# A change to a kernel

A Trainium2 kernel in raw Bass for eight cores. Each change is traced through the code before it is run; then its result is given, and at the end why.

## The inputs

From the reference program:

~~~python
D_MODEL = 1024
BATCH = 8
SEQ = 2048
DEPTH = 1
D_MIX = D_MODEL
N_DN_HEADS = 4
DN_HEAD_DIM = 128
D_DN = N_DN_HEADS * DN_HEAD_DIM
D_SC = D_MIX - D_DN
DN_CONV = 4
SC_CONV = 3
CHUNK = 64
D_FF = 4 * D_MODEL
EPS = 1e-6
D_IN = 4 * D_DN + 2 * N_DN_HEADS + 3 * D_SC
SPLIT_OFFSETS = (3 * D_DN, 4 * D_DN, 4 * D_DN + N_DN_HEADS, 4 * D_DN + 2 * N_DN_HEADS,
                 4 * D_DN + 2 * N_DN_HEADS + D_SC, 4 * D_DN + 2 * N_DN_HEADS + 2 * D_SC)
def setup_inputs(seed: int = 0) -> dict:
    key = jax.random.key(seed)
    ks = jax.random.split(key, 20)
    L, D = DEPTH, D_MODEL
    def nrm(k, shape, scale):
        return jax.random.normal(k, shape, jnp.float32) * scale
    def gain(k, shape):
        return 1.0 + 0.02 * jax.random.normal(k, shape, jnp.float32)
    dt = jnp.exp(jax.random.uniform(ks[9], (L, N_DN_HEADS), jnp.float32,
                                    float(np.log(1e-3)), float(np.log(1e-1))))
    return {
        "x": jax.random.normal(ks[0], (BATCH, SEQ, D), jnp.float32),
        "c": jax.random.normal(ks[1], (BATCH, D), jnp.float32),
        "w_ada": nrm(ks[2], (L, D, 6 * D), 0.5 * D ** -0.5),
        "b_ada": nrm(ks[3], (L, 6 * D), 0.01),
        "pre_mix_norm_w": gain(ks[4], (L, D)),
        "post_mix_norm_w": gain(ks[5], (L, D)),
        "w_in": nrm(ks[6], (L, D, D_IN), D ** -0.5),
        "dn_conv_w": nrm(ks[7], (L, DN_CONV, 3 * D_DN), DN_CONV ** -0.5),
        "dn_a_log": jnp.log(jax.random.uniform(ks[8], (L, N_DN_HEADS), jnp.float32, 1.0, 16.0)),
        "dn_dt_bias": dt + jnp.log(-jnp.expm1(-dt)),
        "dn_norm_w": gain(ks[10], (L, DN_HEAD_DIM)),
        "sc_conv_w": nrm(ks[11], (L, SC_CONV, D_SC), SC_CONV ** -0.5),
        "w_out": nrm(ks[12], (L, D_MIX, D), D_MIX ** -0.5),
        "pre_ffn_norm_w": gain(ks[13], (L, D)),
        "post_ffn_norm_w": gain(ks[14], (L, D)),
        "w_ff1": nrm(ks[15], (L, D, D_FF), D ** -0.5),
        "w_ff2": nrm(ks[16], (L, D_FF, D), D_FF ** -0.5),
    }
~~~

## The kernel

This version passes the check below. Parts that the changes do not touch are left out, as marked.

~~~python
import contextlib
import numpy as np
import ml_dtypes
import concourse.bass as bass
import concourse.mybir as mybir
from concourse.bass_utils import run_bass_kernel_spmd
F32 = mybir.dt.float32
BF16 = mybir.dt.bfloat16
ALU = mybir.AluOpType
AF = mybir.ActivationFunctionType
NCORES = 8
SEQ = 2048
D = 1024
DIN = 3592
NH = 4
DH = 128
DFF = 4096
EPS = 1e-6
NT = SEQ // 128
GT = 4
NGR = NT // GT
GTOK = GT * 128
NEG = -1e9
WIN_C0 = [0, 512, 1024, 1536, 2056, 2568, 3080]
WIN_Q, WIN_Z, WIN_B, WIN_C, WIN_H = 0, 3, 4, 5, 6
GATE_C0 = 2048
TB = 2
NG = NT // TB
NHS = 8
NBLK = NG * 4
NPRE = 4
NACC = 3
DN_STEPS = 25
def v4(ap):
    return ap.rearrange("p (h n) -> p h n", h=4)
def bc_inner(col4):
    return col4.unsqueeze(2).to_broadcast([128, 4, 128])
def bc_mid(m):
    return m.unsqueeze(1).to_broadcast([128, 4, 128])
class Ticks:
    def __init__(self):
        self.parts = [{}, {}, {}]
        self.now = 0
        self.small = set()
    def room(self, lag):
        while any(self.now + lag + d in self.small for d in (-1, 0, 1)):
            lag += 1
        self.small.add(self.now + lag)
        return lag
    def put(self, part, lag, step):
        self.parts[part].setdefault(self.now + lag, []).append(step)
    def listed(self):
        end = max(max(p) for p in self.parts if p) + 1
        return [s for n in range(end) for p in self.parts for s in p.get(n, [])]
def spread(items, a, b):
    return [(a + (b - a) * (i + 0.5) / len(items), it) for i, it in enumerate(items)]
def order_a():
    tk = Ticks()
    def half(kind, idx, part, second):
        tk.put(0, 0, (kind, idx, part, second))
        if not second:
            return
        if kind == "q":
            g, c = idx // 12, idx % 12
            tk.put(1, 0, ("q", idx, 0, 2))
            for j in range(3):
                tk.put(1, 1 + j, ("q", idx, 0, 3 + j))
            tk.put(1, 4, ("q", idx, 0, 6))
            tk.put(1, 5, ("q", idx, 0, 7))
            if c < 8 and c % 2 == 1:
                tk.put(1, 6, ("ssq", g * 4 + c // 2, 0, 0))
                tk.put(1, tk.room(7), ("ssq", g * 4 + c // 2, 0, 1))
            if c == 7:
                for k in range(3):
                    tk.put(1, 10 + k, ("gb", g, 0, k))
                lag = tk.room(13)
                for k in range(3):
                    tk.put(1, lag + k, ("gb", g, 0, 3 + k))
        elif kind == "z":
            tk.put(1, 0, ("z", idx, 0, 2))
            tk.put(1, 0, ("z", idx, 0, 3))
        elif kind == "sc":
            tk.put(1, 0, ("sc", idx, part, 2))
            if part == 1:
                for j in range(3):
                    tk.put(1, 1 + j, ("sc", idx, 1, 3 + j))
        elif kind == "op":
            tk.put(1, 0, ("op", idx, part, 2))
            tk.put(1, 1, ("op", idx, part, 3))
    def ln_group(g, at, gap):
        for p in range(2):
            t0 = g * GT + 2 * p
            base = at + p * 4 * gap
            for a in range(2):
                for k in range(3):
                    tk.put(1, base + a * gap + k, ("ln", t0 + a, 0, k))
            tk.put(1, base + 2 * gap + 2, ("ht", t0 // 2, 0, 0))
            tk.put(0, base + 2 * gap + 3, ("ht", t0 // 2, 0, 1))
    def place(t, k):
        if t == NT - 3:
            return t * DN_STEPS / 2.0 + k * 0.72
        if t == NT - 1:
            return t * DN_STEPS / 2.0 - 6.5 + k * 0.8
        return t * DN_STEPS / 2.0 + k
    delta = sorted([(place(t, k), t, k) for t in range(NT) for k in range(DN_STEPS)])
    ln_group(0, 0, 3)
    tk.now += 22
    at, ready, cur, since = 0, [], None, 0
    for r in range(NGR + 1):
        more = r < NGR
        tk.now += 1
        units = []
        if more:
            tk.put(0, 0, ("gates", r, 0, 0))
            tk.small.add(tk.now)
            units += spread([("q", r * 12 + c, 0) for c in range(12)], 0, 0.85)
        if r > 0:
            ss = []
            for i in range(4 * r - 4, 4 * r):
                ss += [("sc", i, 0), ("sc", i, 1), ("z", i, 0), ("sc", i, 2)]
            units += spread(ss, 0, 0.9)
        units = [it for _, it in sorted(units)]
        if r + 1 < NGR:
            ln_group(r + 1, 2, 6 if r > 0 else 3)
        ada = [("ada", j, 0, 0) for j in range(4, 12)] if r == 1 else []
        side = [[("lnb", t, 0, k)] for t in range(TB) for k in range(7)] if not more else []
        if side:
            side.append([("lnb", t, 0, 7) for t in range(TB)] + [("h2", 0, 0, 0)])
        n_dn = 0 if r == 0 else len([d for d in delta if d[0] < r * 50 or not more])
        n_tick = 2 * (len(units) + (8 if r > 1 else 2))
        start, t0 = at, tk.now
        while units or cur or at < n_dn or ada or side or (ready and not more):
            n = tk.now - t0
            if cur:
                half(*cur, 1)
                cur = None
            else:
                late = any(u[0] == "sc" for u in units)
                due = [x for x in ready if x[0] <= tk.now and not (x[1][1] // GT == r - 1 and (late or r == 1))]
                if due and (not units or since >= 3) and not any(tk.now + d in tk.small for d in range(3)):
                    cur, since = due[0][1], 0
                    ready.remove(due[0])
                elif units:
                    cur, since = units.pop(0), since + 1
                if cur:
                    half(*cur, 0)
            if ada and n % 7 == 4:
                tk.put(1, tk.room(0), ada.pop(0))
            if side and n >= 6 and not (units and side[0][0][1] > 0):
                for step in side.pop(0):
                    tk.put(1, 0, step)
            want = 2 * (n + 1) if not more else (n + 1) * (n_dn - start) // n_tick
            left = 2
            while at < n_dn and at - start < want and left > 0:
                _, t, k = delta[at]
                tk.put(2, 0, ("dn", t, 0, k))
                at += 1
                left -= 1
                if k == DN_STEPS - 1:
                    ready += [(tk.now + 3, ("op", t, nh)) for nh in range(2)]
            tk.now += 1
        if r == 0:
            tk.now += 8
    return tk.listed()
def order_b():
    out = []
    side_ln = [[("lnb", t, 0, k) for t in range(g * TB, g * TB + TB) for k in range(8)] + [("h2", g, 0, 0)] for g in range(NG)]
    out += [("ff1", 0, p, 0) for p in range(NHS // 2)]
    for b in range(NBLK):
        g = b // 4
        if b + 1 < NBLK:
            out += [("ff1", b + 1, p, 0) for p in range(NHS // 2)]
        for u in range(4):
            out.append(("ff2", b, u, 0))
            if b % 4 == 3 and u % 2 == 1:
                out += [("epi", g, u // 2, k) for k in range(5)]
            elif b % 4 < 3 and g + 1 < NG and not (b % 4 == 0 and u < 2):
                out += side_ln[g + 1][:2]
                side_ln[g + 1] = side_ln[g + 1][2:]
    assert not any(side_ln[1:])
    return out
OA = order_a()
OB = order_b()
RING = {}
for _s in OA:
    if (_s[0] in ("q", "z", "sc", "op") and _s[3] == 0) or _s[0] in ("gates", "ada") or (_s[0] == "ssq" and _s[3] == 1) or (_s[0] == "gb" and _s[3] == 3):
        RING[_s[:3]] = 4 + len(RING)
RING_USER = {n: key for key, n in RING.items()}
RING_DONE = {}
for _s in OA:
    if _s[:3] in RING and not (_s[0] in ("q", "z", "sc", "op") and _s[3] != 1) and not (_s[0] == "ssq" and _s[3] != 1) and not (_s[0] == "gb" and _s[3] != 3):
        RING_DONE[_s[:3]] = 5 + len(RING_DONE)
assert len(RING_DONE) == len(RING)
PRE_USE = {}
for _s in OA:
    if (_s[0] in ("q", "z") and _s[3] == 2) or (_s[0] == "sc" and _s[2:] == (0, 2)):
        PRE_USE[_s[:2]] = len(PRE_USE)
PRE_USER = {n: key for key, n in PRE_USE.items()}
ACC_USE = {}
for _s in OA:
    if (_s[0] == "q" and _s[3] == 2) or (_s[0] == "sc" and _s[2:] == (1, 3)):
        ACC_USE[_s[:2]] = len(ACC_USE)
ACC_USER = {n: key for key, n in ACC_USE.items()}
T0_USE = [(_s[0], _s[1]) for _s in OA if (_s[0] == "ht" and _s[3] == 0) or (_s[0] == "dn" and _s[3] == 24) or (_s[0] == "lnb" and _s[3] == 7 and _s[1] % 2 == 0)]
T1_USE = [(_s[0], _s[1]) for _s in OA if (_s[0] == "ht" and _s[3] == 0) or (_s[0] == "dn" and _s[3] == 2) or (_s[0] == "lnb" and _s[3] == 7 and _s[1] % 2 == 0)]
SM_AT = {}
for _s in OA:
    if _s[0] == "gates" or (_s[0] == "ssq" and _s[3] == 1) or (_s[0] == "gb" and _s[3] == 3):
        SM_AT[_s[:2]] = len(SM_AT) + 1
PE_MARKS = ["gr", "tr", "mk", "kk", "qk", "x0"]
for _k in range(1, 7):
    PE_MARKS += ["y%d" % _k] + (["x%d" % _k] if _k < 6 else []) + ["w%d" % _k]
PE_MARKS += ["s1", "pr", "o", "s3", "tro"]
ACT_MARKS = ["egr", "DT", "X0"]
for _k in range(1, 7):
    ACT_MARKS += (["X%d" % _k] if _k < 6 else []) + ["W%d" % _k]
ACT_MARKS += ["vn", "sq", "Sb", "oc"]
DVE_MARKS = ["vk", "qke", "BT", "att", "W0"] + ["Y%d" % _k for _k in range(1, 7)] + ["r", "S", "ov", "on", "onz"]
POOL_MARKS = ["grep", "dg", "pw"]
PE_AT = {m: i + 1 for i, m in enumerate(PE_MARKS)}
ACT_AT = {m: i + 1 for i, m in enumerate(ACT_MARKS)}
DVE_AT = {m: i + 1 for i, m in enumerate(DVE_MARKS)}
POOL_AT = {m: i + 1 for i, m in enumerate(POOL_MARKS)}
PD_FILLS = ["gr", "kk", "qk", "x0"]
for _k in range(1, 7):
    PD_FILLS += ["y%d" % _k] + (["x%d" % _k] if _k < 6 else []) + ["w%d" % _k]
PD_FILLS += ["s1", "pr", "o", "s3"]
PD_FREED = {"gr": ("act", "DT"), "kk": ("dve", "BT"), "qk": ("dve", "att"), "x0": ("act", "X0"),
            "s1": ("dve", "r"), "pr": ("act", "vn"), "o": ("dve", "on"), "s3": ("dve", "S")}
for _k in range(1, 7):
    PD_FREED.update({"y%d" % _k: ("dve", "Y%d" % _k), "x%d" % _k: ("act", "X%d" % _k), "w%d" % _k: ("act", "W%d" % _k)})
PD_NO = {m: i for i, m in enumerate(PD_FILLS)}
FF_AT = [("sc", NT - GT, 0, 2), ("z", NT - GT, 0, 2), [s for s in OA if s[0] == "sc" and s[2:] == (2, 2)][-1], ("dn", NT - 1, 0, 8)]
def build_program():
    nc = bass.Bass("TRN2", target_bir_lowering=False)
    def din(name, shape, dt=F32):
        return nc.dram_tensor(name, list(shape), dt, kind="ExternalInput").ap()
    x_d = din("x", [SEQ, D])
    ccol_d = din("ccol", [128, 8])
    wada_d = din("w_ada", [D, 6 * D]).rearrange("(kc p) n -> p kc n", p=128)
    badac_d = din("b_ada_col", [128, 6, 8])
    bada_d = din("b_ada", [6 * D])
    wprec_d = din("w_pre_col", [128, 8])
    wpreffnc_d = din("w_preffn_col", [128, 8])
    wpost_d = din("w_post", [D])
    wpostffn_d = din("w_postffn", [D])
    win_d = din("w_in", [D, DIN]).rearrange("(kc p) n -> p kc n", p=128)
    cw_d = din("dn_conv_col", [128, 12, 4])
    alog_d = din("dn_a_log", [NH])
    dtb_d = din("dn_dt_bias", [NH])
    nw_d = din("dn_norm_w", [DH]).rearrange("(p o) -> p o", o=1)
    scw_d = din("sc_conv_col", [128, 4, 3])
    wout_d = din("w_out", [D, D]).rearrange("(kc p) n -> p kc n", p=128)
    wff1_d = din("w_ff1", [D, DFF]).rearrange("(kc p) n -> p kc n", p=128)
    wff2_d = din("w_ff2", [DFF, D]).rearrange("(fc p) n -> p fc n", p=128)
    identb_d = din("ident_bf", [128, 128], BF16)
    tri_d = din("tri", [128, 128])
    masks_d = din("masks", [128, 8, 128], BF16)
    out_d = nc.dram_tensor("out", [SEQ, D], F32, kind="ExternalOutput").ap()
    st = contextlib.ExitStack()
    with st:
        TOTAL = 212736
        arena_t = st.enter_context(nc.sbuf_tensor("arena", [128, TOTAL // 2], BF16))
        class Arena:
            def __init__(self, base, size):
                self.base, self.size, self.cur = base, size, 0
            def alloc(self, nbytes, dt=BF16):
                nbytes = (nbytes + 15) // 16 * 16
                assert self.cur + nbytes <= self.size, (self.cur, nbytes, self.size)
                off = self.base + self.cur
                self.cur += nbytes
                ap = arena_t[:, off // 2:(off + nbytes) // 2]
                return ap.bitcast(F32) if dt == F32 else ap
        P_SZ, R1_SZ, R3_SZ, A_SZ = 16 * 1024, 64 * 1024, 34 * 1024, 64 * 1024
        BS_SZ = TOTAL - (P_SZ + R1_SZ + R3_SZ + A_SZ)
        R1_BASE, R3_BASE, A_BASE, BS_BASE = P_SZ, P_SZ + R1_SZ, P_SZ + R1_SZ + R3_SZ, P_SZ + R1_SZ + R3_SZ + A_SZ
        AP_ = Arena(0, P_SZ)
        R1 = arena_t[:, R1_BASE // 2:R3_BASE // 2]
        R3 = arena_t[:, R3_BASE // 2:A_BASE // 2]
        RA = arena_t[:, A_BASE // 2:BS_BASE // 2]
        WIN_BYTES = 8 * DIN * 2
        A1t = Arena(R1_BASE + WIN_BYTES, R1_SZ - WIN_BYTES)
        AA = Arena(A_BASE, A_SZ)
# ... lines 284 to 286 left out
        pbanks = [st.enter_context(nc.psum_tensor("pb%d" % i, [128, 512], F32)) for i in range(6)]
        pbanks = [t[:, :] for t in pbanks]
        ptbs = [st.enter_context(nc.psum_tensor("ptb%d" % i, [128, 1024], BF16)) for i in range(2)]
        ptbs = [t[:, :] for t in ptbs]
        PD = [pbanks[2:4], pbanks[4:6]]
# ... lines 292 to 326 left out
        hT3 = AA.alloc(8 * GTOK * 2).rearrange("p (k n) -> p k n", k=8)
        hTs = [ocatT[:, :, (g + 1) * GTOK:(g + 2) * GTOK] for g in range(NGR - 1)] + [hT3]
        wst2 = [hT3, wout_r[:, 4096:8192].rearrange("p (k n) -> p k n", k=8)]
        xin2 = wout_r[:, 2048:4096].bitcast(F32)
        PREB = (GTOK + 3) * 4
        PRE = [AA.alloc(PREB, F32) for _ in range(2)]
        ACC = [AA.alloc(GTOK * 4, F32) for _ in range(2)]
        late_r = AA.alloc(12 * GTOK * 2)
        qkvT.append(late_r.rearrange("p (c n) -> p c n", c=12))
        Sst = AA.alloc(2048, F32)
        XN = [ABt.alloc(2048) for _ in range(2)]
        xin = ABt.alloc(4096, F32)
        PRE.append(ABt.alloc(PREB, F32))
        PRE.append(A1t.alloc(PREB, F32))
        ACC.append(A1t.alloc(GTOK * 4, F32))
        SQ_r = A1t.alloc(2 * GTOK * 2)
        SQ = SQ_r.rearrange("p (c n) -> p c n", c=2)
        gx, ax, ss = A1t.alloc(128, F32), A1t.alloc(128, F32), A1t.alloc(128, F32)
        Lk, GG = A1t.alloc(64, F32), A1t.alloc(128, F32)
        class Group:
            def __init__(self):
                self.gl, self.vks = ABs.alloc(128, F32), ABs.alloc(128, F32)
                self.bd, self.egl, self.qeps = ABs.alloc(64, F32), ABs.alloc(64, F32), ABs.alloc(64, F32)
        GRP = [Group(), Group()]
        halo = ABs.alloc(12 * 3 * 4, F32).rearrange("p (c j) -> p c j", c=12)
        halo2 = ABs.alloc(4 * 2 * 4, F32).rearrange("p (c j) -> p c j", c=4)
        SCOL = [ABs.alloc(16, F32) for _ in range(4)]
        class Set:
            def __init__(self, ar, ay):
                self.grep = ar.alloc(2048, F32)
                gb = self.grep.bitcast(BF16)
                self.vn, self.X = gb[:, 0:512], gb[:, 512:1024]
                self.egr = self.r = ar.alloc(1024)
                self.DT = self.W = ar.alloc(1024)
# ... lines 361 to 367 left out
                self.oc = ABs.alloc(48, F32)
        set_base = A_BASE + AA.cur
        DNS = [Set(AA, AA), Set(AA, A1t)]
        XE = [late_r[:, i * 2048:(i + 1) * 2048].bitcast(F32) for i in range(3)]
        XE += [Arena(set_base + i * 4096, 4096).alloc(4096, F32) for i in range(5)]
        assert set_base + 5 * 4096 <= A_BASE + AA.cur
        def x_of(t):
            return XE[t] if t < 8 else xin2 if t in (9, 11) else xin
# ... lines 376 to 378 left out
        XB = [None, None, AB2.alloc(4096, F32), AB2.alloc(4096, F32)]
        hidT = [AB2.alloc(NHS * TB * 128 * 2).rearrange("p (k n) -> p k n", k=NHS) for _ in range(2)]
        XB[0], XB[1] = AB2.alloc(4096, F32), AB2.alloc(4096, F32)
        RT = [AB2.alloc(2048, F32) for _ in range(2)]
        BCL = [ABs.alloc(16, F32) for _ in range(2)]
        BCE = [ABs.alloc(16, F32) for _ in range(2)]
        XN2 = [SQ_r, ACC[2].bitcast(BF16), early.bitcast(BF16)]
        ETM = [crep_r.bitcast(F32), masks_r.bitcast(F32)]
        def xn2_of(t):
            return XN2[min(t, 2)]
        def sem(name):
            return st.enter_context(nc.semaphore(name))
# ... lines 391 to 451 left out
        ADA_POS = {0: 1, 1: 0, 3: 3, 4: 2}
        ADA_INC = {0: 1, 1: 2, 2: 2, 3: 1, 4: 2, 5: 2}
        ada_after = np.cumsum([ADA_INC[j // 2] for j in range(12)]).tolist()
        BST_USE = {j: i for i, j in enumerate([4, 5, 10, 11])}
        GBP, GBA = 11, 6
        def ring_done(kind, idx, part):
            return RING_DONE[(kind, idx, part)]
        def ring_bank(kind, idx, part):
            return pbanks[RING[(kind, idx, part)] % 2]
        def pre_of(kind, idx):
            return PRE[PRE_USE[(kind, idx)] % NPRE]
        def acc_of(kind, idx):
            return ACC[ACC_USE[(kind, idx)] % NACC]
        def mark(sems, table, size, t, m):
            return sems[t % 2], t // 2 * size + table[m]
        def pe_mark(t, m):
            return mark(d_pe, PE_AT, len(PE_MARKS), t, m)
        def act_mark(t, m):
            return mark(d_act, ACT_AT, len(ACT_MARKS), t, m)
        def dve_mark(t, m):
            return mark(d_dve, DVE_AT, len(DVE_MARKS), t, m)
        def pool_mark(t, m):
            return mark(d_pool, POOL_AT, len(POOL_MARKS), t, m)
        def set_bank(t, m):
            return PD[t % 2][(t // 2 * len(PD_FILLS) + PD_NO[m]) % 2]
        def x_landed(eng, t):
            if t < 8:
                eng.wait_ge(xe_in[t // 2], 32)
            elif t in (9, 11):
                eng.wait_ge(xin_in[1], 16 * (t // 2 - 3))
            else:
                eng.wait_ge(xin_in[0], 16 * (t // 2 - 3 if t < 12 else t - 9))
        def heads():
            return [slice(h * 128, (h + 1) * 128) for h in range(NH)]
# ... lines 486 to 498 left out
        def acc_free(eng, kind, idx):
            n = ACC_USE[(kind, idx)]
            if n < NACC:
                return
            was, j = ACC_USER[n - NACC]
            if was == "q":
                eng.wait_ge(qk_dve, j + 1)
            else:
                eng.wait_ge(sc_dve, j + 1)
        def old_group(eng, g, m):
            if g >= 2:
                for t in (4 * (g - 2) + 2, 4 * (g - 2) + 3):
                    eng.wait_ge(*dve_mark(t, m))
        def pe_program(pe):
            def fill(kind, idx, part):
                n = RING[(kind, idx, part)]
                if n - 2 < 4:
                    pe.wait_ge(ada_dve, ada_after[n - 2])
                    return pbanks[n % 2]
                was, j, at = RING_USER[n - 2]
                if was == "q":
                    pe.wait_ge(tap_act, j + 1)
                elif was == "z":
                    pe.wait_ge(zg_dve, j + 1)
                elif was == "sc":
                    pe.wait_ge((sc_act, sc_ch, sc_dve)[at], j + 1)
                elif was == "op":
                    pe.wait_ge(yo_dve, 2 * j + at + 1)
                elif was == "ada":
                    pe.wait_ge(ada_dve, ada_after[j])
                else:
                    pe.wait_ge(sm_act, SM_AT[(was, j)])
                return pbanks[n % 2]
            def ada(j, ps):
                stg = wst[j] if j < 4 else wst2[j % 2]
                if j < 4:
# ... lines 535 to 546 left out
            def t_free(uses, n, act_side):
                if n == 0:
                    return
                was, j = uses[n - 1]
                if was == "ht":
                    pe.wait_ge(hT_act if act_side else hT_dve, 4 * (j + 1))
                elif was == "dn":
                    pe.wait_ge(*(act_mark(j, "oc") if act_side else dve_mark(j, "vk")))
                else:
                    pe.wait_ge(h2_act if act_side else h2_dve, 4)
            def lnb(t):
                pe.wait_ge(lb_act, 2 * t + 2)
                if t >= 2:
                    pe.wait_ge(h2_act, 4 * (t // 2))
                    pe.wait_ge(h2_dve, 4 * (t // 2))
                elif t == 0:
                    t_free(T0_USE, T0_USE.index(("lnb", 0)), True)
                    t_free(T1_USE, T1_USE.index(("lnb", 0)), False)
                for kc in range(8):
                    at = (kc % 4) * 256 + t % 2 * 128
                    i = pe.transpose(ptbs[kc // 4][:, at:at + 128], xn2_of(t)[:, kc * 128:(kc + 1) * 128], ident)
                i.then_inc(lb_pe, 1)
            pe.wait_ge(cact_dve, 13)
            for j in range(4):
                if j >= 2:
                    pe.wait_ge(ada_dve, ada_after[j - 2])
                ada(j, pbanks[j % 2])
            for kind, idx, part, step in OA:
                if kind == "ht" and step == 0:
                    if idx == 0:
                        pe.wait_ge(const_in[0], 16)
                    pe.wait_ge(ln_act, 4 * idx + 4)
                    t_free(T0_USE, T0_USE.index(("ht", idx)), True)
                    t_free(T1_USE, T1_USE.index(("ht", idx)), False)
                    for a in range(2):
                        for kc in range(8):
                            at = (kc % 4) * 256 + a * 128
                            i = pe.transpose(ptbs[kc // 4][:, at:at + 128], XN[a][:, kc * 128:(kc + 1) * 128], ident)
                    i.then_inc(ht_pe, 1)
                elif kind == "gates":
# ... lines 587 to 590 left out
                    ps = fill(kind, idx, part)
                    for t in range(GT):
                        for kc in range(8):
                            i = pe.matmul(ps[:, t * 8:t * 8 + 8], lhsT=hTs[idx][:, kc, t * 128:(t + 1) * 128], rhs=wgate_s[:, kc, :], start=(kc == 0), stop=(kc == 7))
                    i.then_inc(ring_pe, 1)
                elif kind in ("q", "z", "sc") and step < 2:
                    if kind == "q":
                        g, c, sl = idx // 12, idx % 4, idx % 12 // 4
                    elif kind == "z":
                        g, c, sl = idx // GT, idx % GT, WIN_Z
                    else:
                        g, c, sl = idx // 4, idx % 4, (WIN_C, WIN_H, WIN_B)[part]
# ... lines 603 to 613 left out
                elif kind == "op" and step < 2:
                    if step == 0:
                        if idx == 0:
                            pe.wait_ge(wout_rdy, 2)
                        pe.wait_ge(*act_mark(idx, "oc"))
                        pe.wait_ge(sc_dve, 4 * (idx // GT + 1))
                        fill(kind, idx, part)
                    ps = ring_bank(kind, idx, part)
# ... lines 622 to 625 left out
                elif kind == "ssq" and step == 1:
                    pe.wait_ge(sq_dve, idx + 1)
                    ps = fill(kind, idx, part)
                    for j in range(2):
                        for t in range(GT):
                            i = pe.matmul(ps[:, j * 4 + t:j * 4 + t + 1], lhsT=SQ[:, j, t * 128:(t + 1) * 128], rhs=onesb[:, 0:1])
                    i.then_inc(ring_pe, 1)
                elif kind == "gb" and step == 3:
                    pe.wait_ge(gb_pool, GBP * idx + 7)
                    ps = fill(kind, idx, part)
                    g4 = GRP[idx % 2].gl.rearrange("p (t c) -> p t c", t=4)[:, :, 0:4]
                    pe.matmul(ps[:, 0:16], lhsT=tri, rhs=g4)
                    pe.matmul(ps[:, 16:32], lhsT=onesf, rhs=g4).then_inc(ring_pe, 1)
                elif kind == "ada":
                    ada(idx, fill(kind, idx, part))
                elif kind == "lnb" and step == 7:
                    lnb(idx)
                elif kind == "dn":
                    t, g = idx, idx // GT
                    B, inc = DNS[t % 2], d_pe[t % 2]
                    qkv = qkvT[g % 2]
                    cols = slice(t % GT * 128, (t % GT + 1) * 128)
                    def bank(m):
                        n = t // 2 * len(PD_FILLS) + PD_NO[m]
                        if n >= 2:
                            r0, was = divmod(n - 2, len(PD_FILLS))
                            eng, at = PD_FREED[PD_FILLS[was]]
                            pe.wait_ge(*(act_mark if eng == "act" else dve_mark)(2 * r0 + t % 2, at))
                        elif t < 2:
                            pe.wait_ge(ada_dve, ada_after[3])
                        return set_bank(t, m)
# ... lines 657 to 746 left out
            for kind, i0, i1, i2 in OB:
                if kind == "lnb" and i2 == 7:
                    lnb(i0)
                elif kind == "ff1":
# ... lines 751 to 758 left out
                    if n < 2:
                        pe.wait_ge(yo_dve, 2 * NT)
                    else:
                        pe.wait_ge(relu_act, n - 1)
# ... lines 763 to 788 left out
        def act_program(act):
# ... lines 790 to 793 left out
            def lnb(t, k):
                xb, xn2 = XB[t % 4], xn2_of(t)
                bc = BCL[t % 2]
                if k == 4:
                    act.wait_ge(lb_dve, 5 * t + 5)
                    act.activation(out=xn2, in_=xb, func=AF.Square, accum_out=bc[:, 2:3]).then_inc(lb_act, 1)
                elif k == 6:
                    act.wait_ge(lb_pool, 4 * t + 4)
                    act.activation(out=xn2, in_=xb, func=AF.Identity, scale=bc[:, 3:4]).then_inc(lb_act, 1)
            def h2(g):
                act.wait_ge(lb_pe, TB * (g + 1))
                for kc in range(4):
                    act.activation(out=yT[:, kc, g * 256:(g + 1) * 256], in_=ptbs[0][:, kc * 256:(kc + 1) * 256], func=AF.Identity,
                                   bias=modc[:, 3, kc:kc + 1], scale=modc[:, 2, kc:kc + 1]).then_inc(h2_act, 1)
            for kind, idx, part, step in OA:
# ... lines 809 to 847 left out
                elif kind == "ssq" and step == 1:
                    b = idx % 4
                    act.wait_ge(ring_pe, ring_done(kind, idx, part))
                    if idx >= 4:
                        act.wait_ge(gb_pool, GBP * (idx // 4 - 1) + 9)
                    act.copy(out=ss[:, b * 8:b * 8 + 8], in_=ring_bank(kind, idx, part)[:, 0:8]).then_inc(sm_act, 1)
                elif kind == "gb":
                    G = GRP[idx % 2]
                    if step == 1:
# ... lines 857 to 860 left out
                        act.wait_ge(sm_act, SM_AT[("ssq", 4 * idx + 3)])
                        act.activation(out=Lk.rearrange("p (t h) -> p t h", t=4), in_=ss[:, 16:32].rearrange("p (h t) -> p t h", t=4), func=AF.Ln, bias=EPS).then_inc(gb_act, 1)
                        act.wait_ge(gb_act, GBA * idx + 3)
                        old_group(act, idx, "ov")
# ... lines 865 to 955 left out
        def dve_program(dve):
# ... lines 957 to 972 left out
            dve.tensor_scalar(out=cwt, in0=cwt, scalar1=0.5, scalar2=None, op0=ALU.mult).then_inc(cact_dve, 1)
            def ada(j, ps):
                vec, half = j // 2, j % 2
                had = ada_after[j] - ADA_INC[vec]
                dve.wait_ge(ring_pe, j + 1 if j < 4 else ring_done("ada", j, 0))
                if vec in (2, 5):
                    Gs = (Gm if vec == 2 else Gf)[:, half * 512:(half + 1) * 512]
# ... lines 980 to 996 left out
            def lnb(t, k):
# ... lines 998 to 1004 left out
                elif k in (2, 3):
                    nh = k - 2
                    hs = slice(nh * 512, (nh + 1) * 512)
                    if nh == 0:
                        dve.wait_ge(lb_pool, 4 * t + 2)
                        if t == 1:
                            dve.wait_ge(sc_dve, 4 * NGR)
                        elif t >= 3:
                            dve.wait_ge(lb_pe, t)
# ... lines 1014 to 1020 left out
            def h2(g):
                dve.wait_ge(lb_pe, TB * (g + 1))
                for kc in range(4, 8):
                    dve.tensor_scalar(out=yT[:, kc, g * 256:(g + 1) * 256], in0=ptbs[1][:, (kc - 4) * 256:(kc - 3) * 256],
                                      scalar1=modc[:, 2, kc:kc + 1], scalar2=modc[:, 3, kc:kc + 1], op0=ALU.mult, op1=ALU.add).then_inc(h2_dve, 1)
            for j in range(4):
                ada(j, pbanks[j % 2])
            for kind, idx, part, step in OA:
                if kind == "ht" and step == 1:
                    g = idx // 2
# ... lines 1031 to 1077 left out
                            dve.tensor_tensor(out=pre[:, 3:3 + GTOK], in0=ring_bank("sc", idx, 1), in1=pre[:, 3:3 + GTOK], op=ALU.mult).then_inc(sc_ch, 1)
# ... lines 1079 to 1090 left out
                        dve.tensor_tensor(out=ocatT[:, 4 + c, g * GTOK:(g + 1) * GTOK], in0=ring_bank("sc", idx, 2), in1=acc_of("sc", idx), op=ALU.mult).then_inc(sc_dve, 1)
                elif kind == "op":
# ... lines 1093 to 1097 left out
                    elif step == 3:
                        u = 2 * idx + part
                        dve.wait_ge(yo_act, u + 1)
                        dve.tensor_copy(out=yT[:, part * 4:(part + 1) * 4, idx * 128:(idx + 1) * 128], in_=v4(ring_bank("op", idx, part))).then_inc(yo_dve, 1)
                elif kind == "ada":
                    ada(idx, ring_bank("ada", idx, 0))
                elif kind == "lnb":
                    lnb(idx, step)
                elif kind == "h2":
                    h2(idx)
                elif kind == "dn":
                    t, g = idx, idx // GT
                    B, G, inc = DNS[t % 2], GRP[g % 2], d_dve[t % 2]
                    qkv = qkvT[g % 2]
                    cols = slice(t % GT * 128, (t % GT + 1) * 128)
                    if step == 2:
                        dve.wait_ge(*pe_mark(t, "tr"))
                        dve.wait_ge(gb_act, GBA * (g + 1))
                        dve.tensor_tensor(out=B.vk.rearrange("p (c n) -> p c n", c=8), in0=ptbs[1].rearrange("p (c n) -> p c n", c=8),
                                          in1=G.vks[:, t % GT * 8:t % GT * 8 + 8].unsqueeze(2).to_broadcast([128, 8, 128]), op=ALU.mult).then_inc(inc, 1)
                    elif step == 3:
                        dve.wait_ge(*act_mark(t, "egr"))
# ... lines 1120 to 1143 left out
                    elif step == 21:
# ... lines 1145 to 1150 left out
                        for h, hs in enumerate(heads()):
                            c = t % GT * 4 + h
                            i = dve.scalar_tensor_tensor(out=Sst[:, hs], in0=Sst[:, hs], scalar=G.egl[:, c:c + 1], in1=set_bank(t, "s3")[:, hs], op0=ALU.mult, op1=ALU.add)
                        i.then_inc(inc, 1)
                    elif step == 22:
                        dve.wait_ge(*act_mark(t, "sq"))
                        dve.wait_ge(gb_pool, GBP * (g + 1))
                        dve.scalar_tensor_tensor(out=B.oc[:, 4:8], in0=B.oc[:, 0:4], scalar=1.0 / DH, in1=G.qeps[:, t % GT * 4:t % GT * 4 + 4], op0=ALU.mult, op1=ALU.add).then_inc(inc, 1)
                    elif step == 23:
                        dve.wait_ge(*pool_mark(t, "pw"))
# ... lines 1161 to 1193 left out
        def pool_program(pool):
# ... lines 1195 to 1216 left out
            def root(out, in_, scale, shift, done, before):
                pool.tensor_scalar(out=out, in0=in_, scalar1=scale, scalar2=shift, op0=ALU.mult, op1=ALU.add).then_inc(done, 1)
                pool.wait_ge(done, before + 1)
                pool.tensor_tensor(out=out, in0=out, in1=nhalf[:, 0:1], op=ALU.pow).then_inc(done, 1)
            def lnb(t, k):
                bc = BCL[t % 2]
                if k == 1:
                    pool.wait_ge(lb_dve, 5 * t + 1)
                    root(bc[:, 1:2], bc[:, 0:1], 1.0 / D, EPS, lb_pool, 4 * t)
                elif k == 5:
                    pool.wait_ge(lb_act, 2 * t + 1)
                    root(bc[:, 3:4], bc[:, 2:3], 1.0 / D, EPS, lb_pool, 4 * t + 2)
            def load_ff1(i):
                pool.dma_start(out=ff1_s[i], in_=wff1_d[:, :, i * 512:(i + 1) * 512]).then_inc(ff1_in[i], 16)
            def load_ff2(i):
                pool.dma_start(out=ff2_s[:, i * 4:(i + 1) * 4, :], in_=wff2_d[:, i * 4:(i + 1) * 4, :]).then_inc(ff2_in[i], 16)
            for kind, idx, part, step in OA:
# ... lines 1234 to 1252 left out
                    pool.tensor_copy(out=pre_of("sc", idx)[:, 1:3], in_=halo2[:, c, :]).then_inc(pre2_head, 1)
# ... lines 1254 to 1256 left out
                    pool.tensor_copy(out=halo2[:, idx % 4, :], in_=pre_of("sc", idx)[:, GTOK + 1:GTOK + 3]).then_inc(halo2_saved, 1)
                elif kind == "gb":
                    G = GRP[idx % 2]
# ... lines 1260 to 1262 left out
                    if step == 0:
# ... lines 1264 to 1269 left out
                        pool.wait_ge(gb_pool, g0 + 2)
                        pool.tensor_scalar(out=ax, in0=gx, scalar1=-1.0, scalar2=0.0, op0=ALU.mult, op1=ALU.max).then_inc(gb_pool, 1)
                        pool.wait_ge(gb_pool, g0 + 3)
                        pool.tensor_scalar(out=gx, in0=gx, scalar1=0.0, scalar2=None, op0=ALU.max).then_inc(gb_pool, 1)
                        pool.wait_ge(gb_pool, g0 + 4)
                        pool.tensor_tensor(out=ax, in0=ax, in1=gx, op=ALU.add).then_inc(gb_pool, 1)
                    elif step == 2:
# ... lines 1277 to 1282 left out
                        pool.wait_ge(sm_act, SM_AT[("ssq", 4 * idx + 3)])
                        pool.tensor_scalar(out=G.qeps.rearrange("p (t h) -> p t h", t=4), in0=ss[:, 0:16].rearrange("p (h t) -> p t h", t=4),
                                           scalar1=EPS * DH, scalar2=EPS * EPS * DH, op0=ALU.mult, op1=ALU.add).then_inc(gb_pool, 1)
                        pool.wait_ge(gb_act, GBA * idx + 4)
                        pool.wait_ge(gb_pool, g0 + 7)
                        pool.tensor_tensor(out=G.bd.rearrange("p (t h) -> p t h", t=4), in0=s8[:, :, 4:8], in1=Lk.rearrange("p (t h) -> p t h", t=4), op=ALU.subtract).then_inc(gb_pool, 1)
                    elif step == 4:
                        pool.wait_ge(sm_act, SM_AT[("gb", idx)])
                        pool.wait_ge(gb_pool, g0 + 9)
                        pool.tensor_tensor(out=G.bd, in0=G.bd, in1=GG[:, 0:16], op=ALU.subtract).then_inc(gb_pool, 1)
                        pool.wait_ge(gb_pool, g0 + 10)
                        pool.tensor_tensor(out=Lk, in0=G.bd, in1=GG[:, 16:32], op=ALU.add).then_inc(gb_pool, 1)
                elif kind == "ada":
                    if idx < 10:
                        pool.wait_ge(ring_pe, ring_done("ada", idx, 0))
                        pool.dma_start(out=wst2[idx % 2], in_=wada_d[:, :, (idx + 2) * 512:(idx + 3) * 512]).then_inc(wst2_in[idx % 2], 16)
                    elif idx == 11:
                        pool.wait_ge(ada_dve, ada_after[11])
                        pool.wait_ge(ln_act, 2 * 12)
                        for i in range(2):
                            pool.dma_start(out=wout_s[:, :, i * 512:(i + 1) * 512], in_=wout_d[:, :, i * 512:(i + 1) * 512]).then_inc(wout_in[i], 16)
                elif kind == "lnb":
                    lnb(idx, step)
                elif kind == "dn":
                    t, g = idx, idx // GT
                    B, G, inc = DNS[t % 2], GRP[g % 2], d_pool[t % 2]
                    if step == 0:
                        pool.wait_ge(gb_pool, GBP * g + 7)
                        if t >= 2:
                            pool.wait_ge(*pe_mark(t - 2, "s3"))
                        else:
                            pool.wait_ge(ln_act, 2 * 8)
                        pool.tensor_copy(out=v4(B.grep), in_=bc_inner(G.gl[:, t % GT * 8:t % GT * 8 + 4])).then_inc(inc, 1)
                    elif step == 4:
                        pool.wait_ge(*dve_mark(t, "BT"))
                        pool.affine_select(out=v4(B.BT), in_=v4(B.BT), pattern=[[0, 4], [1, 128]], compare_op=ALU.not_equal, fill=-1.0, base=0, channel_multiplier=-1).then_inc(inc, 1)
                    elif step == 22:
                        pool.wait_ge(*dve_mark(t, "ov"))
                        pool.tensor_tensor(out=B.oc[:, 8:12], in0=B.oc[:, 4:8], in1=nhalf, op=ALU.pow).then_inc(inc, 1)
                if (kind, idx, part, step) == FF_AT[0]:
                    pool.wait_ge(ring_pe, ring_done("q", 12 * NGR - 1, 0))
                    for i in range(3):
                        load_ff1(i)
                elif (kind, idx, part, step) == FF_AT[1]:
                    for t in range(NT - 8, NT - 4):
                        pool.wait_ge(*pe_mark(t, "qk"))
                        pool.wait_ge(*dve_mark(t, "qke"))
                    load_ff2(0)
                elif (kind, idx, part, step) == FF_AT[2]:
                    pool.wait_ge(sc_dve, 4 * NGR)
                    pool.wait_ge(zg_dve, NT)
                    pool.wait_ge(halo2_saved, 4 * NGR)
                    load_ff1(3)
                    load_ff2(1)
                    load_ff1(4)
                    load_ff1(5)
                    load_ff2(2)
                    load_ff1(6)
                elif (kind, idx, part, step) == FF_AT[3]:
                    for t in range(NT - 4, NT):
                        pool.wait_ge(*pe_mark(t, "qk"))
                        pool.wait_ge(*dve_mark(t, "qke"))
                    load_ff2(3)
            for t in (NT - 2, NT - 1):
                pool.wait_ge(*dve_mark(t, "onz"))
                pool.wait_ge(*act_mark(t, "oc"))
            pool.wait_ge(lb_pe, TB)
            load_ff1(7)
            for i in range(4, 8):
                load_ff2(i)
            for kind, i0, i1, i2 in OB:
                if kind == "lnb":
                    lnb(i0, i2)
                elif kind == "epi" and i2 == 2:
                    t = i0 * TB + i1
                    bc = BCE[t % 2]
                    pool.wait_ge(ep_dve, 5 * t + 1)
                    root(bc[:, 3:4], bc[:, 2:3], 1.0 / D, EPS, ep_pool, 2 * t)
        def sp_program(sp):
            loads = [(ident, identb_d), (tri, tri_d), (masks, masks_d), (nwc, nw_d), (dtb, dtb_d.partition_broadcast(128)),
                     (alog, alog_d.partition_broadcast(128)), (ccol, ccol_d), (cwt, cw_d), (scwt, scw_d), (badac, badac_d), (wnc[:, 0, :], wprec_d), (wnc[:, 1, :], wpreffnc_d)]
            def load_x(t, signal):
                sp.dma_start(out=x_of(t), in_=x_d[t * 128:(t + 1) * 128, :]).then_inc(signal, 16)
            for i in (6, 5, 9, 10, 11, 0):
                sp.dma_start(out=loads[i][0], in_=loads[i][1]).then_inc(const_in[i], 16)
            for t in range(4):
                load_x(t, xe_in[t // 2])
            for i in (7, 4, 1, 3, 8, 2):
                sp.dma_start(out=loads[i][0], in_=loads[i][1]).then_inc(const_in[i], 16)
            for t in range(4, 8):
                load_x(t, xe_in[t // 2])
            load_x(8, xin_in[0])
            load_x(9, xin_in[1])
            def load_b(j):
                vec, half = j // 2, j % 2
                cols = slice(half * 512, (half + 1) * 512)
                sp.dma_start(out=(Gm if vec == 2 else Gf)[:, cols], in_=bada_d[j * 512:(j + 1) * 512].partition_broadcast(128)).then_inc(bst_in[0], 16)
                sp.dma_start(out=bst, in_=(wpost_d if vec == 2 else wpostffn_d)[cols].partition_broadcast(128)).then_inc(bst_in[1], 16)
            for kind, idx, part, step in OA:
                if kind == "ln" and step == 0:
                    if idx == 3:
                        load_b(4)
                    if idx >= 10:
                        sp.wait_ge(ln_act, 2 * (idx if idx >= 13 else idx - 1))
                        load_x(idx, xin_in[1 if idx == 11 else 0])
                elif kind == "ada" and idx in (4, 5, 10):
                    sp.wait_ge(ada_dve, ada_after[idx])
                    load_b({4: 5, 5: 10, 10: 11}[idx])
            sp.wait_ge(ln_act, 2 * NT)
            sp.wait_ge(ht_pe, NT // 2)
            for t in range(4):
                if t == 2:
                    sp.wait_ge(ring_pe, ring_done("op", NT - 1, 1))
                sp.dma_start(out=XB[t], in_=x_d[t * 128:(t + 1) * 128, :]).then_inc(xb_in[t], 16)
            for t in range(NT):
                sp.wait_ge(ep_dve, 5 * (t + 1))
                sp.dma_start(out=out_d[t * 128:(t + 1) * 128, :], in_=XB[t % 4]).then_inc(out_done[t % 4], 16)
                if t + 4 < NT:
                    sp.wait_ge(out_done[t % 4], 16 * (t // 4 + 1))
                    sp.dma_start(out=XB[t % 4], in_=x_d[(t + 4) * 128:(t + 5) * 128, :]).then_inc(xb_in[t % 4], 16)
            for i in range(4):
                sp.wait_ge(out_done[i], 16 * (NT // 4))
        with nc.Block() as block:
            block.tensor(pe_program)
# ... lines 1407 to 1424 left out
def make_in_maps(x, c, w_ada, b_ada, pre_mix_norm_w, post_mix_norm_w, w_in, dn_conv_w, dn_a_log, dn_dt_bias,
# ... lines 1426 to 1442 left out
    for b in range(NCORES):
        m = dict(shared)
        m["x"] = x[b]
        m["ccol"] = f(c[b].reshape(8, 128).T)
        maps.append(m)
    return maps
def kernel(**inputs):
    nc = build_program()
    in_maps = make_in_maps(**inputs)
    res = run_bass_kernel_spmd(nc, in_maps, core_ids=list(range(NCORES)))
    return np.stack([np.asarray(r["out"], dtype=np.float32) for r in res.results], axis=0)
~~~

## The check

Each version is built for the chip and then run in the instruction-level simulator with its race detector on. The run must end, and the outputs must be finite and agree with the reference within bounds. A version can fail by a data race, a semaphore race, a deadlock, NaN or inf, wrong values, a read of memory that it has not written, or a refusal by the build. The simulator fills memory that was never written with NaN and refuses most reads of bytes that still belong to an earlier tile.

## Change 1, to the kernel above

~~~diff
--- before.py
+++ after.py
@@ -31,6 +31,8 @@
 NPRE = 4
 NACC = 3
 DN_STEPS = 25
+GATE_STEP = 23
+START = 0.6
 def v4(ap):
     return ap.rearrange("p (h n) -> p h n", h=4)
 def bc_inner(col4):
@@ -56,6 +58,7 @@
     return [(a + (b - a) * (i + 0.5) / len(items), it) for i, it in enumerate(items)]
 def order_a():
     tk = Ticks()
+    group_at, gate_at, conv_at = {}, {}, {}
     def half(kind, idx, part, second):
         tk.put(0, 0, (kind, idx, part, second))
         if not second:
@@ -67,6 +70,7 @@
                 tk.put(1, 1 + j, ("q", idx, 0, 3 + j))
             tk.put(1, 4, ("q", idx, 0, 6))
             tk.put(1, 5, ("q", idx, 0, 7))
+            group_at[g] = max(group_at.get(g, 0), tk.now + 5)
             if c < 8 and c % 2 == 1:
                 tk.put(1, 6, ("ssq", g * 4 + c // 2, 0, 0))
                 tk.put(1, tk.room(7), ("ssq", g * 4 + c // 2, 0, 1))
@@ -76,11 +80,14 @@
                 lag = tk.room(13)
                 for k in range(3):
                     tk.put(1, lag + k, ("gb", g, 0, 3 + k))
+                group_at[g] = max(group_at[g], tk.now + lag + 2)
         elif kind == "z":
             tk.put(1, 0, ("z", idx, 0, 2))
             tk.put(1, 0, ("z", idx, 0, 3))
+            gate_at[idx] = tk.now
         elif kind == "sc":
             tk.put(1, 0, ("sc", idx, part, 2))
+            conv_at[(idx, part)] = tk.now
             if part == 1:
                 for j in range(3):
                     tk.put(1, 1 + j, ("sc", idx, 1, 3 + j))
@@ -113,12 +120,10 @@
         if more:
             tk.put(0, 0, ("gates", r, 0, 0))
             tk.small.add(tk.now)
-            units += spread([("q", r * 12 + c, 0) for c in range(12)], 0, 0.85)
+            units += spread([("q", r * 12 + c, 0) for c in range(12)], 0, 0.5)
         if r > 0:
-            ss = []
-            for i in range(4 * r - 4, 4 * r):
-                ss += [("sc", i, 0), ("sc", i, 1), ("z", i, 0), ("sc", i, 2)]
-            units += spread(ss, 0, 0.9)
+            units += spread([("z", i, 0) for i in range(4 * r - 4, 4 * r)], 0, 0.7)
+            units += spread([("sc", i, p) for i in range(4 * r - 4, 4 * r) for p in range(3)], 0.15, 1)
         units = [it for _, it in sorted(units)]
         if r + 1 < NGR:
             ln_group(r + 1, 2, 6 if r > 0 else 3)
@@ -126,17 +131,15 @@
         side = [[("lnb", t, 0, k)] for t in range(TB) for k in range(7)] if not more else []
         if side:
             side.append([("lnb", t, 0, 7) for t in range(TB)] + [("h2", 0, 0, 0)])
-        n_dn = 0 if r == 0 else len([d for d in delta if d[0] < r * 50 or not more])
-        n_tick = 2 * (len(units) + (8 if r > 1 else 2))
-        start, t0 = at, tk.now
-        while units or cur or at < n_dn or ada or side or (ready and not more):
+        n_tick = 2 * (len(units) + (8 if r > 1 else 2)) if r > 0 else 44
+        t0 = tk.now
+        while units or cur or ada or side or (more and tk.now - t0 < n_tick) or (not more and (ready or at < len(delta))):
             n = tk.now - t0
             if cur:
                 half(*cur, 1)
                 cur = None
             else:
-                late = any(u[0] == "sc" for u in units)
-                due = [x for x in ready if x[0] <= tk.now and not (x[1][1] // GT == r - 1 and (late or r == 1))]
+                due = [x for x in ready if x[0] <= tk.now and r > 1 and conv_at.get((x[1][1] // GT * 4 + 3, 2), tk.now) < tk.now]
                 if due and (not units or since >= 3) and not any(tk.now + d in tk.small for d in range(3)):
                     cur, since = due[0][1], 0
                     ready.remove(due[0])
@@ -149,18 +152,18 @@
             if side and n >= 6 and not (units and side[0][0][1] > 0):
                 for step in side.pop(0):
                     tk.put(1, 0, step)
-            want = 2 * (n + 1) if not more else (n + 1) * (n_dn - start) // n_tick
+            aim = 50 * (r - START) + 50.0 * (n + 1) / n_tick if more else 999
             left = 2
-            while at < n_dn and at - start < want and left > 0:
+            while at < len(delta) and delta[at][0] < aim and left > 0:
                 _, t, k = delta[at]
+                if group_at.get(t // GT, tk.now) >= tk.now or (k == GATE_STEP and gate_at.get(t, tk.now) >= tk.now):
+                    break
                 tk.put(2, 0, ("dn", t, 0, k))
                 at += 1
                 left -= 1
                 if k == DN_STEPS - 1:
                     ready += [(tk.now + 3, ("op", t, nh)) for nh in range(2)]
             tk.now += 1
-        if r == 0:
-            tk.now += 8
     return tk.listed()
 def order_b():
     out = []
@@ -230,7 +233,7 @@
 for _k in range(1, 7):
     PD_FREED.update({"y%d" % _k: ("dve", "Y%d" % _k), "x%d" % _k: ("act", "X%d" % _k), "w%d" % _k: ("act", "W%d" % _k)})
 PD_NO = {m: i for i, m in enumerate(PD_FILLS)}
-FF_AT = [("sc", NT - GT, 0, 2), ("z", NT - GT, 0, 2), [s for s in OA if s[0] == "sc" and s[2:] == (2, 2)][-1], ("dn", NT - 1, 0, 8)]
+FF_AT = [("gb", NGR - 1, 0, 5), ("z", NT - GT, 0, 2), [s for s in OA if s[0] == "sc" and s[2:] == (2, 2)][-1], ("dn", NT - 1, 0, 8)]
 def build_program():
     nc = bass.Bass("TRN2", target_bir_lowering=False)
     def din(name, shape, dt=F32):
~~~

### Trace

1. The hunks, in order.
 - Constants `GATE_STEP = 23` and `START = 0.6`.
 - `order_a` gains the dicts `group_at, gate_at, conv_at`, filled in `half` for q/gb, z and sc.
 - Unit lists: q is spread over 0 to 0.5 (was 0.85). z (0 to 0.7) and sc (0.15 to 1) become two separate spreads. The old fixed order `sc0, sc1, z, sc2` goes.
 - Loop: `n_dn`, `start` and `late` go. Rounds run at least `n_tick` ticks. Ops are admitted by `r > 1` and `conv_at`.
 - dn steps are admitted by `aim`, `group_at` and `gate_at`. The 8 idle ticks after round 0 go.
 - `FF_AT[0]` becomes `("gb", NGR - 1, 0, 5)`.
 - No buffer, bank, semaphore or shape is new. Only OA, the tables built from it (`RING`, `PRE_USE`, `ACC_USE` and `T0_USE` among them) and `FF_AT[0]` change.

2. How OA binds the engines. Each program walks OA in order, so each engine issues its work in list order and blocks at its waits. A wait is safe when its increment belongs to an earlier OA entry, and fatal when the same engine makes that increment at a later entry.

3. Early dn: does dn of tile 0 overwrite x tiles 3 to 7, which lie in the `DNS` sets? In round 0 the 12 q units take n = 0 to 23. c = 7 has its second half at n = 15, so gb ends at about n = 30, and c = 11 gives 23 + 5 = 28. dn therefore starts after about n = 30, with aim 50*(-0.6) + 50*32/44 = 6.4 at n = 31. `ln_group(1, 2, 3)` places its last ln step at n = 19. Pool step 0 for t < 2 has `pool.wait_ge(ln_act, 2 * 8)`, and all sixteen increments come from earlier entries. PE needs `grep` from that step first. This closes.

4. Early dn against z and op: can step 23 come before its gate? The loop breaks while `gate_at.get(t, tk.now) >= tk.now`, so the z entry sits at a smaller tick. An op needs `conv_at[(4g+3, 2)] < tk.now`, so the four `sc_dve` increments that PE waits for stand earlier. Both close.

5. Ring banks: can an op and a small fill collide? An op drains at step 3, two ticks after its first half. The test `any(tk.now + d in tk.small for d in range(3))` is kept. Ada's `room(0)` fills come in round 1, where `r > 1` bars ops. At a round's end an op begun at tick k drains at k + 2, while the next gates fill lies at k + 3. This closes.

6. Removed order: what did the z between sc1 and sc2 do? `half` gives part 1 the entries
 `tk.put(1, 1 + j, ("sc", idx, 1, 3 + j))`
 for j = 0, 1, 2. If the second half of part 1 is at tick k, steps 3, 4, 5 are at k+1, k+2, k+3. Step 3 is where `ACC_USE` takes a slot, and `SC_CONV` is 3, so steps 3 to 5 match the three taps into that ACC slot. Part 2's step 2 is entered at its own second half, and there DVE runs
 `in0=ring_bank("sc", idx, 2), in1=acc_of("sc", idx)`.
 In the old order z took k+1 and k+2, so part 2 had k+3 and k+4. Its step 2 at k+4 followed step 5 at k+3, with one tick to spare.

7. New order, round 1, by hand. q sits at 0.0208 + 0.0417i, the last at 0.479. z sits at 0.0875, 0.2625, 0.4375, 0.6125. The twelve sc units sit at 0.1854 + 0.0708i.
 - idx 0: part 1 at 0.2563, part 2 at 0.3271. z1 and q (0.2708, 0.3125) lie between. Fine.
 - idx 1: part 1 at 0.4688, part 2 at 0.5396. q at 0.479 lies between. Part 2's step 2 is at k+4. Fine.
 - idx 2: part 0 at 0.6104, z3 at 0.6125, part 1 at 0.6813, part 2 at 0.7521. Nothing lies between the last two.
 Ops are barred in round 1, so nothing else is inserted.

8. Ticks for idx 2. Before part 1 come 12 q, 4 z and 7 sc units, so part 1 is unit 23 at n = 46 and 47. Steps 3, 4, 5 fall at n = 48, 49, 50. Part 2 is unit 24 at n = 48 and 49, and its step 2 is at n = 49, part 1 of the tick. OA thus holds `("sc", 2, 2, 2)` before `("sc", 2, 1, 5)`. idx 3 (0.8229, 0.8938, 0.9646) repeats this, and later rounds have such pairs too.

9. What does that inversion do? The last tap adds to a tensor already in ACC. The branch that holds the DVE sc steps is left out just before the printed multiply, so the engine of step 5 and the semaphore are not printed. A tap that sums two tensors fits DVE. The Pool sc lines shown are only head and halo copies, and an ACTIVATE computes func(scale * in + bias) with at most a per-partition bias. The Trainium skill states that a same-engine Vector read-after-write still needs a semaphore, and the passing version is race-checked, so the multiply is most likely preceded by a wait on the finished taps. With the new order DVE stands at that wait at n = 49 while the tap it needs lies behind it in its own queue at n = 50, and that queue is strict FIFO by the same skill's PSUM page. The count cannot arrive. `sc_dve` then stays short, PE stops at the refill of that bank, and the other engines follow.

10. Could the wait be met otherwise? Only if step 5 were run by another engine, or were no tap. Without any wait the multiply would use two taps of three, which means a race or wrong values. The tap count, `ACC_USE` at step 3 and the one-tick margin of the old order all speak for a tap.

11. `FF_AT[0]`: Pool at gb 3 step 5 waits for the last q of group 3. In round 3 other units are mixed among c = 8 to 11, so that q may stand later in OA than gb step 5, about 15 ticks after c = 7. Pool also serves q heads and dn steps, so this is a second possible stall, but round 1 comes first.

12. Ranking. The inversion at idx 2 of round 1 is fixed by the list and met on every schedule. Its expected form is DVE waiting on its own later instruction. A race or stale accumulator is the less likely form, since the wait lines are left out. The forecast is a deadlock.

Verdict before the run: it deadlocks (chance of passing: 6 in 100).

### Result

The version deadlocked.

~~~text
DeadlockException: Deadlock detected!
simulate(): machine quiescent with 5 timeline(s) still parked — deadlock:
  Core 0: DVE waits for an instruction of its own.
  Core 0: DVE is stuck at I-11323 (EventSemaphore, just before kernel.py:1094): sc_conv1 (Sem168) is 2 and must be >= 3. DVE I-11331 (TensorScalarPtr, kernel.py:1090) would add 1, but comes 8 instructions after this wait, on the same engine; 13 more instructions would add to it.
  Core 0: PL is stuck at I-13526 (EventSemaphore, just before kernel.py:1321): d_dve0 (Sem179) is 34 and must be >= 35. DVE I-11327 (TensorTensor, kernel.py:1129) would add 1, but comes 4 instructions after I-11323, where DVE is stuck; 93 more instructions would add to it.
  Core 0: SP is stuck at I-14234 (EventSemaphore, just before kernel.py:1368): ln_act (Sem144) is 24 and must be >= 26. ACT I-9246 (Activation, kernel.py:818) would add 1, but comes 60 instructions after I-9186, where ACT is stuck; 7 more instructions would add to it.
  Core 0: PE is stuck at I-1647 (EventSemaphore, just before kernel.py:715): d_dve1 (Sem180) is 26 and must be >= 27. DVE I-11329 (TensorTensor, kernel.py:1142) would add 1, but comes 6 instructions after I-11323, where DVE is stuck; 101 more instructions would add to it.
  Core 0: ACT is stuck at I-9186 (EventSemaphore, just before kernel.py:924): d_pe1 (Sem176) is 50 and must be >= 51. PE I-1653 (Matmult, kernel.py:715) would add 1, but comes 6 instructions after I-1647, where PE is stuck; 173 more instructions would add to it.
~~~

## Trying a fix

Steps 8 and 9 found this fault: `("sc", 2, 2, 2)` precedes `("sc", 2, 1, 5)`, so DVE waits at I-11323 for `sc_conv1` to reach 3 while its own I-11331 would add that count. The other four timelines follow. Part 2 must start at least two ticks after part 1's second half. Step 11's slip is mended too: `gb` step 5 precedes the last q of group 3.

~~~diff
--- before.py
+++ after.py
@@ -144,5 +144,5 @@
                     cur, since = due[0][1], 0
                     ready.remove(due[0])
-                elif units:
+                elif units and not (units[0][0] == "sc" and units[0][2] == 2 and tk.now < conv_at[(units[0][1], 1)] + 2):
                     cur, since = units.pop(0), since + 1
                 if cur:
@@ -234,5 +234,5 @@
     PD_FREED.update({"y%d" % _k: ("dve", "Y%d" % _k), "x%d" % _k: ("act", "X%d" % _k), "w%d" % _k: ("act", "W%d" % _k)})
 PD_NO = {m: i for i, m in enumerate(PD_FILLS)}
-FF_AT = [("gb", NGR - 1, 0, 5), ("z", NT - GT, 0, 2), [s for s in OA if s[0] == "sc" and s[2:] == (2, 2)][-1], ("dn", NT - 1, 0, 8)]
+FF_AT = [("sc", NT - GT, 0, 2), ("z", NT - GT, 0, 2), [s for s in OA if s[0] == "sc" and s[2:] == (2, 2)][-1], ("dn", NT - 1, 0, 8)]
 def build_program():
     nc = bass.Bass("TRN2", target_bir_lowering=False)
~~~

With part 1's second half at tick k, part 2 now ends at k+3 or later, and its step 2 is appended after step 5. Ring drains keep their lag. `FF_AT[0]` in round 4 follows every q unit, so Pool's wait has its increment behind it. The main risk is a later stall or race from the earlier dn steps, or from `FF_AT[1]` now coming before `FF_AT[0]`. The recounted ACC and PRE uses leave room, so passing is likelier than not. Chance of passing: 75 in 100.

The patched version failed with a data race.

~~~text
RaceCondition: Single-core race (core 0)
WRITE(arena) without proper synchronization with prior op WRITE(arena) that updates ff2_in3 to 16, but this WRITE only waited on ff2_in3 >= 0. The prior op is SDMA packets on SWDGE queue 0 (qPoolDynamic) engines 0,1,2,3,4,5,6,7,8,9,10,11,12,13,14,15 (#26 on engine 0).
Prior Instruction I-13971 :  PL DMACopy out=[dt.bfloat16@arena_set+70656:[[106368, 128], [1024, 4], [1, 1024]]] in=[dt.float32@w_ff2_set+1572864:[[1024, 128], [131072, 4], [1, 1024]]] queue=qPoolDynamic mode=Copy oob_is_err=True cce_op=AluOpType.bypass single_packet=False ant_dge_precooked=False  update:S[ff2_in3]+=16
Current Instruction I-10101 : ACT Activation out=[dt.float32@arena_set+35848:[[53184, 128], [1, 512]]] in=[dt.float32@arena_set+18467:[[53184, 128], [1, 512]], 0, dt.float32@arena_set+3829:[[53184, 128], [1, 1]], 0] func=ActivationFunctionType.Identity  update:S[sc_tap]++1
~~~

### A second try, on top of the first

The deadlock is gone; a fault it hid now shows. ACT's I-10101 adds to `sc_tap` and writes 512 float32 from byte 4*35848 = 143392 of `arena`. Pool's I-13971, `load_ff2(3)`, writes 8192 bytes per partition from byte 141312, so it covers that ACC buffer. It runs at `("dn", NT - 1, 0, 8)` and waits only for `qk` and `qke`. In the passing order `FF_AT[2]`, with its `sc_dve` wait, came first. Round 4 now begins with dn nearly caught up, issues up to two steps a tick, and reaches dn 15 step 8 before the last sc units. Adding the `sc_dve` wait there would stop Pool ahead of work DVE needs. The load must move behind both: `("op", NT - 1, 0, 0)` requires dn 15's end and `conv_at[(15, 2)]` on an earlier tick.

~~~diff
--- before.py
+++ after.py
@@ -234,5 +234,5 @@
     PD_FREED.update({"y%d" % _k: ("dve", "Y%d" % _k), "x%d" % _k: ("act", "X%d" % _k), "w%d" % _k: ("act", "W%d" % _k)})
 PD_NO = {m: i for i, m in enumerate(PD_FILLS)}
-FF_AT = [("sc", NT - GT, 0, 2), ("z", NT - GT, 0, 2), [s for s in OA if s[0] == "sc" and s[2:] == (2, 2)][-1], ("dn", NT - 1, 0, 8)]
+FF_AT = [("sc", NT - GT, 0, 2), ("z", NT - GT, 0, 2), [s for s in OA if s[0] == "sc" and s[2:] == (2, 2)][-1], ("op", NT - 1, 0, 0)]
 def build_program():
     nc = bass.Bass("TRN2", target_bir_lowering=False)
~~~

Pool reaches `FF_AT[3]` after `FF_AT[2]`, having waited for all sixteen `sc_dve` counts, so every ACC write and read is ordered before the load. The `qk` and `qke` waits point to earlier entries and cannot stall. The load stays within the Pool walk of OA, ahead of the later ff2 loads. What remains is another buffer reuse that leaned on the old order, such as the lnb steps of round 4. Chance of passing: 77 in 100.

The patched version passed the check.

The check's pass shows both reported faults cured; the patched version was not run on a chip. The `FF_AT[0]` hunk was never tested alone. It gives up the change's earlier `ff1` loads. `load_ff2(3)` now waits for the entry `("op", NT - 1, 0, 0)`. That is later than needed: the later of `("dn", NT - 1, 0, 8)` and `FF_AT[2]` supplies the order. The hold leaves a tick without a unit where no op is due.

## Why change 1 failed

Each engine issues its own list in order, as the walk of `OA` shows, so a wait must come after any increment that its own engine makes for it. Before the change a z between parts 1 and 2 of each sc unit put part 2's step 2 at k+4 or later. The skill's PSUM page calls VectorE's queue strict FIFO, so a chip would hang too (not run).

The second fault follows another rule: a load over a reused buffer must be ordered after every former use by a compute instruction, directly or through other waits, by waits or explicit drains that the issuing engine makes there or earlier. At `FF_AT[3]` only `qk` and `qke` are waited for. The last uses of ACC by sc were covered only because Pool had already passed `FF_AT[2]`. The change let dn run ahead of sc, and that cover was lost.

The trace in hindsight. Steps 6 to 9 decided the first fault: idx 2 at n = 49 against 50 recounts correctly.
False: step 9, "PE stops at the refill of that bank": PE is parked on `d_dve1`, 26 needing 27. False: step 1, "Rounds run at least `n_tick` ticks": only while `more` holds; the last round is exempt. False in part: step 6, "so part 2 had k+3 and k+4": this holds only where nothing but the z lay between; in rounds 1 to 3 the old sort also put at least one q there, so the margin was wider.
Steps 9 and 10 inferred the wait and the tap's engine from left-out lines; the message bears out both.
Step 11's doubt was not run. Its timing stands: gb step 5 comes 15 ticks after c = 7, and the last q's second half at least 16, since 7 units lie between. The patched version avoids it, because `FF_AT[0]` is back at `("sc", NT - GT, 0, 2)` in round 4, after all q units.
Missed: the trace tested `FF_AT[0]` alone. It did not ask whether the unchanged entry `("dn", NT - 1, 0, 8)` still follows the last sc unit, and so passed over the race on ACC.

To carry over. When a change reorders a static issue list, recount for each unit the ticks between its delayed steps and the step that consumes them on the same in-order engine, above all where a removed neighbour had supplied the gap. Then check each load into reused memory that is tied to a list entry: its waits or explicit drains, with those its engine has already passed, must still cover every former use by a compute instruction.
